# A change to a kernel

A Trainium2 kernel in raw Bass. Each change is traced through the code before it is run; then its result is given, and at the end why.

## The inputs

From the reference program:

~~~python
D_MODEL = 2048
BATCH = 1
SEQ = 256
DEPTH = 1
CTX_LEN = 256
GRID_W = 64
GLA_HEADS = 4
GLA_V_WIDTH = D_MODEL // 2
GLA_K_WIDTH = GLA_V_WIDTH // 2
GLA_HEAD_K = GLA_K_WIDTH // GLA_HEADS
GLA_HEAD_V = GLA_V_WIDTH // GLA_HEADS
GLA_GATE_RANK = 16
GLA_GATE_TEMP = 16.0
GLA_CHUNK = 64
HY_WIDTH = D_MODEL // 2
HY_EMB_DIM = 33
HY_FILTER_HIDDEN = 64
HY_N_INNER = 2
HY_FAST_DECAY = 0.3
HY_SLOW_DECAY = 1.5
HY_DECAY_TARGET = 1e-2
FFN_HIDDEN = ((8 * D_MODEL // 3 + 255) // 256) * 256
NORM_EPS = 1e-6
IN_SIZES = (GLA_K_WIDTH, GLA_K_WIDTH, GLA_V_WIDTH, GLA_GATE_RANK, GLA_GATE_RANK,
            GLA_V_WIDTH, 3 * HY_WIDTH, 2 * D_MODEL)
IN_WIDTH = sum(IN_SIZES)
IN_OFFSETS = tuple(sum(IN_SIZES[:i + 1]) for i in range(len(IN_SIZES) - 1))
CTX_COL_START = IN_SIZES[0]
CTX_COL_END = sum(IN_SIZES[:5])
kernel_name = "hybrid_gla_hyena_dit_layer"
~~~

The reference program's inputs, by name, type and shape:

~~~text
x: float32 [1, 256, 2048]
c: float32 [1, 2048]
ctx: float32 [1, 256, 2048]
c_ctx: float32 [2048]
w_ada: float32 [1, 2048, 12288]
b_ada: float32 [1, 12288]
norm_pre_mix: float32 [1, 2048]
norm_post_mix: float32 [1, 2048]
norm_pre_ffn: float32 [1, 2048]
norm_post_ffn: float32 [1, 2048]
w_in: float32 [1, 2048, 10272]
gla_wg_f: float32 [1, 16, 512]
gla_bg_f: float32 [1, 512]
gla_wg_b: float32 [1, 16, 512]
gla_bg_b: float32 [1, 512]
gla_norm: float32 [1, 256]
hy_short_w: float32 [1, 3, 3072]
hy_short_b: float32 [1, 3072]
hy_emb_w: float32 [1, 33, 64]
hy_emb_b: float32 [1, 64]
hy_mlp_w: float32 [1, 2, 64, 64]
hy_mlp_b: float32 [1, 2, 64]
hy_freq: float32 [1, 3, 64]
hy_out_w: float32 [1, 64, 2048]
hy_skip: float32 [1, 1024]
p_gla: float32 [1, 1024, 2048]
p_hy: float32 [1, 1024, 2048]
w_out: float32 [1, 2048, 2048]
ffn_gate: float32 [1, 2048, 5632]
ffn_up: float32 [1, 2048, 5632]
ffn_down: float32 [1, 5632, 2048]
~~~

## The kernel

This version passes the check below. Parts that the changes do not touch are left out, as marked.

~~~python
import math
from contextlib import ExitStack
import numpy as np
import concourse.bass as bass
from concourse import mybir
D, SEQ, CTX = 2048, 256, 256
HEADS, DK, DV, RANK = 4, 128, 256, 16
KW_, VW_ = HEADS * DK, HEADS * DV
CHUNK, TEMP = 64, 16.0
HY, EMB, HID = 1024, 33, 64
FFN = 5632
EPS = 1e-6
P = 128
KD = D // P
# ... lines 15 to 18 left out
K_ID, K_ONE, K_TRI, K_TRC, K_REL, K_FWD = 0, 128, 256, 640, 896, 1408
K_SEL = K_FWD + 1024
K_END = K_SEL + 32
def layer(nc, x, c, ctxt, c_ctx, w_ada, b_ada, n_pre_mix, n_post_mix, n_pre_ffn, n_post_ffn, w_in,
# ... lines 23 to 27 left out
    MUL, ADD, SUB = ALU.mult, ALU.add, ALU.subtract
    es = ExitStack()
    with es:
        def sem(name):
            return es.enter_context(nc.semaphore(name))
        KB = 1024
        O_RAW, O_HI, O_A2, O_ACC, O_GB = 0, 32 * KB, 48 * KB, 56 * KB, 64 * KB
        O_HX, O_RC, O_M, O_C = 72 * KB, 104 * KB, 136 * KB, 192 * KB
        O_COL = O_C + K_END * 4
# ... lines 37 to 49 left out
        acc = at("acc", O_ACC, [P, D])
        grow = at("grow", O_GB, [P, D])
# ... lines 52 to 111 left out
        pa = at("pa", O_M + 38 * KB, [P, 2, SEQ])
# ... lines 113 to 119 left out
        hf = at("hf", O_M, [P, FFN // P, SEQ])
        ft = at("ft", O_M + 44 * KB, [P, 4, 512])
# ... lines 122 to 125 left out
        col1 = at("col1", O_COL, [P, P])
        col2 = at("col2", O_COL + 512, [P, 112])
        modc = at("modc", O_COL + 960, [P, 6, KD])
# ... lines 129 to 134 left out
        ones = cp[:, K_ONE:K_ONE + P]
# ... lines 136 to 141 left out
        B_SH1, B_SC1, B_SH2, B_SC2, N_MIX, N_FFN = 32, 48, 64, 80, 96, 112
        G_NORM, SH_W, SH_B, SKIP, L_B, L_F = 0, 2, 74, 98, 106, 109
        ps = es.enter_context(nc.psum_tensor("ps", [P, 4096], f32))
        def bank(b, n=1):
            return ps[:, 512 * b:512 * (b + n)]
        def halves(b, part):
            return bank(b, 2).rearrange("p (t h n) -> p t h n", t=2, h=2)[:, :, part, :]
        kk_dram = nc.dram_tensor("kk_dram", [P, 4 * HY], f32, kind="Internal").ap()
        s_const = sem("s_const")
        s_vec = sem("s_vec")
        s_zero = sem("s_zero")
        s_x, s_ctx = sem("s_x"), sem("s_ctx")
        s_rms, s_norm = sem("s_rms"), sem("s_norm")
        s_lrw, s_tri = sem("s_lrw"), sem("s_tri")
        s_win = sem("s_win")
        ada_in = [sem(f"ada_in{i}") for i in range(3)]
        ada_mm, ada_rows = sem("ada_mm"), sem("ada_rows")
        ada_cols, ada_mod = sem("ada_cols"), sem("ada_mod")
        turned, evt_done, hx_done = sem("turned"), sem("evt_done"), sem("hx_done")
        flt_pe, flt_dve = sem("flt_pe"), sem("flt_dve")
        spec_pe, spec_act = sem("spec_pe"), sem("spec_act")
        kv_pe, kv_ev = sem("kv_pe"), sem("kv_ev")
        s_id, s_vec1 = sem("s_id"), sem("s_vec1")
        t_sem = {e: sem(f"start_{e}") for e in "pda"}
        w_in_s = [sem(f"w_in{i}") for i in range(RING)]
        hi_done, lo_done, mm_done = sem("hi_done"), sem("lo_done"), sem("mm_done")
        ev_act, ev_dve, gate_done = sem("ev_act"), sem("ev_dve"), sem("gate_done")
        x_sem = {e: sem(f"step_{e}") for e in "pda"}
        a2_in = [sem(f"a2_in{i}") for i in range(2)]
        a2_done = sem("a2_done")
        s_wgz, s_kks, s_kkl, s_inv = sem("s_wgz"), sem("s_kks"), sem("s_kkl"), sem("s_inv")
# ... lines 173 to 182 stand in the diff
        y_sq, y_row, y_sum = sem("y_sq"), sem("y_row"), sem("y_sum")
        s_out = sem("s_out")
        c_act, c_dve, c_pe = sem("c_act"), sem("c_dve"), sem("c_pe")
        NKV = 24
# ... lines 187 to 190 left out
        UNITS = [(None, "kv", u % 3, u // 3, False) for u in range(NKV)]
        UNITS += [(n, kind, i, q, q == cnt - 1) for n, (kind, i, cnt) in enumerate(GROUPS)
                  for q in range(cnt)]
        NM = len(UNITS)
        NG = FFN // 256
        NF = 8 * NG
# ... lines 197 to 210 left out
        STEPS = [("lrsum", 0, 25, "apd"), ("decay", 1, 30, "pad"), ("ctxw", 0, 32, "pad"),
                 ("ctxs", 0, 34, "pa"), ("decay", 0, 37, "pad"), ("kstate", 0, 39, "pad"),
                 ("kturn", 0, 41, "pad")]
        for h in range(HEADS):
# ... lines 215 to 226 stand in the diff
        def steps_at(u):
            return [n for n, s in enumerate(STEPS) if s[2] == u]
        def upto(table, engine, n):
            return sum(engine in s[-1] for s in table[:n + 1])
        def enter_step(eng, me, table, sems, n):
            order = table[n][-1]
            k = order.index(me)
            for e in (order[:k] if k else "pda"):
# ... lines 235 to 243 stand in the diff
        START += [("sine", i, "pda") for i in range(3)] + [("filt", 0, "pd")]
        def startno(name, i=0):
            return next(n for n, s in enumerate(START) if s[:2] == (name, i))
        NB = 8
# ... lines 248 to 268 left out
        def _(sp):
# ... lines 270 to 288 left out
            def weight_load(uu):
                if uu == 5:
                    sp.wait_ge(t_sem["p"], upto(START, "p", startno("filt")))
# ... lines 292 to 313 left out
            with sp.Fori(0, NG // 2) as it:
                for j in range(16):
                    w3 = (gate3, up3)[j // 4 % 2]
                    sp.wait_ge(mm_done, it * 16 + (NM + j - RING + 1))
                    sp.dma_start(raw[:, (NM + j) % RING, :].rearrange("p (k n) -> p k n", k=4),
                                 w3[:, 4 * (j % 4):4 * (j % 4) + 4,
                                    bass.ds(it * 512 + 256 * (j // 8), 256)]
                                 ).then_inc(w_in_s[(NM + j) % RING], 16)
            with sp.Fori(0, FFN // P // 4) as it:
                for j in range(8):
                    sp.wait_ge(mm_done, it * 8 + (NM + NF + j - RING + 1))
                    sp.dma_start(raw[:, (NM + NF + j) % RING, :],
                                 w_down[bass.ds(it * 512 + P * (j // 2), P),
                                        1024 * (j % 2):1024 * (j % 2) + 1024]
                                 ).then_inc(w_in_s[(NM + NF + j) % RING], 16)
# ... lines 329 to 335 left out
        def _(pool):
# ... lines 337 to 347 left out
            def a2_load(a):
                if a >= 2:
                    pool.wait_ge(a2_done, a - 1)
                r = a % 32
                c0 = D * A2_CHUNK[a // 32] + 1024 * (r % 2)
# ... lines 353 to 381 stand in the diff
        def _(act):
            mine = [0]
            def link(ins):
                mine[0] += 1
                ins.then_inc(c_act, 1)
                act.wait_ge(c_act, mine[0])
# ... lines 388 to 398 left out
            def start_step(name, i=0):
                enter_step(act, "a", START, t_sem, startno(name, i))
                done = t_sem["a"]
                if name == "turn":
                    act.wait_ge(s_zero, 3)
                    nc.scalar.activation(cs, col1[:, 0:2 * KD].rearrange("p (a k) -> p a k", a=2),
# ... lines 405 to 407 left out
            def square(t):
                act.wait_ge(s_ctx if t >= 2 else s_x, 16)
                link(nc.scalar.activation(junk[:], toks[:, t, :], ACT.Square,
# ... lines 411 to 475 left out
            def evac(n):
# ... lines 477 to 487 left out
                else:
# ... lines 489 to 492 left out
                    nc.scalar.activation(evc[:], halves(b, 1), ACT.Copy).then_inc(ev_act, 1)
# ... lines 494 to 498 left out
            def step(n):
                name, i, _, order = STEPS[n]
                enter_step(act, "a", STEPS, x_sem, n)
                done = x_sem["a"]
# ... lines 503 to 533 left out
                elif name == "uturn":
                    nc.scalar.activation(ut[:].rearrange("p a n -> p (a n)"), bank(0, 4), ACT.Copy
                                         ).then_inc(done, 1)
            for uu in range(NKV + 3, NM):
# ... lines 538 to 543 left out
                for n in steps_at(done):
                    if "a" in STEPS[n][3]:
# ... lines 546 to 555 left out
            for t in range(2):
# ... lines 557 to 559 left out
                if t == 0:
                    for uu in (NM, NM + 1):
                        first_high(uu)
            act.wait_ge(j_act, 3)
            nc.scalar.activation(st[:, 24:26], st[:, 22:24], ACT.Sqrt, bias=eps[:, 0:1],
                                 scale=1.0 / D).then_inc(j_act, 1)
            for uu in (NM + 2, NM + 3):
# ... lines 567 to 572 stand in the diff
                                     bias=modc[:, 5, j:j + 1], scale=modc[:, 4, j:j + 1]
                                     ).then_inc(n_act, 1)
            def high_at(base_u, j, slot, it=None, per=16):
                uu = base_u + j
                off = 0 if it is None else it * per
                use = 0 if it is None else it * (per // RING * 16)
# ... lines 579 to 582 left out
            with act.Fori(0, NG // 2) as it:
                for j in range(4, 20):
                    high_at(NM, j, j % 4, it)
                    if j in (10, 18):
                        k = (j - 10) // 8
                        act.wait_ge(mm_done, it * 16 + (NM + 8 * k + 8))
                        act.wait_ge(f_dve, it * 2 + (k + 1))
                        nc.scalar.activation(ft[:, 0].rearrange("p (t n) -> p t n", t=2),
                                             halves(4 * k, 1), ACT.Copy)
                        nc.scalar.activation(ft[:, 1].rearrange("p (t n) -> p t n", t=2),
                                             halves(4 * k + 2, 1), ACT.Copy).then_inc(f_act, 1)
                    if j in (11, 19):
                        k = (j - 11) // 8
                        act.wait_ge(f_add, it * 2 + (k + 1))
                        nc.scalar.activation(ft[:, 2], ft[:, 2], ACT.Silu).then_inc(f_silu, 1)
            def hidden_high(kt_i, slot, it=None):
                if kt_i >= 4:
                    if it is None:
                        act.wait_ge(mm_done, NM + NF + 2 * (kt_i - 3))
                    else:
                        act.wait_ge(mm_done, it * 8 + (NM + NF + 2 * (kt_i - 3)))
                src = hf[:, kt_i, :] if it is None else \
                    hf[:, bass.ds(it * 4 + kt_i, 1), :].rearrange("p a n -> p (a n)")
                nc.scalar.activation(hs[:, slot, 0:256], src, ACT.Copy).then_inc(hs_hi, 1)
            act.wait_ge(f_dve, 2)
            for k in range(2):
                hidden_high(k, k)
            for j in range(4, 8):
                if j % 2 == 0:
                    hidden_high(j // 2, j // 2)
                high_at(NM + NF, j, j % 4)
# ... lines 614 to 633 left out
        def _(dve):
            mine = [0]
            V = nc.vector
            def link(ins):
                mine[0] += 1
                ins.then_inc(c_dve, 1)
                dve.wait_ge(c_dve, mine[0])
# ... lines 641 to 643 left out
            def start_step(name, i=0):
                enter_step(dve, "d", START, t_sem, startno(name, i))
                done = t_sem["d"]
                if name == "turn":
                    if i == 0:
                        V.tensor_copy(col1[:], bank(4)[:, 0:P]).then_inc(done, 1)
# ... lines 650 to 714 left out
            def kv_evac(b, idx):
# ... lines 716 to 729 left out
                V.tensor_tensor(dst, bank(idx % 4), part, ADD).then_inc(kv_ev, 1)
# ... lines 731 to 768 left out
            def evac(n):
# ... lines 770 to 776 left out
                elif kind in ("g", "mg"):
                    if kind == "g":
                        dve.wait_ge(x_sem["p"], upto(STEPS, "p", stepno("ctxs")))
                    dst = (g if kind == "g" else mg)[:, 2 * i:2 * i + 2]
                    V.tensor_tensor(dst, halves(b, 0), evc[:], ADD).then_inc(ev_dve, 1)
                elif kind == "zh":
# ... lines 783 to 786 left out
                    for t in range(2):
                        j = 2 * i + t
                        ins = V.tensor_scalar(dst[:, t], evc[:, t], taps(1, j),
                                              col2[:, SH_B + j:SH_B + j + 1], MUL, ADD)
                    rows = lambda a, t: a[:, t].rearrange("p (r w) -> p r w", w=64)
                    link(ins)
                    for k, a, z in ((0, slice(1, 64), slice(0, 63)), (2, slice(0, 63), slice(1, 64))):
                        for t in range(2):
                            d = rows(dst, t)[:, :, a]
                            ins = V.scalar_tensor_tensor(d, rows(evc, t)[:, :, z], taps(k, 2 * i + t),
                                                         d, MUL, ADD)
                        if k == 0 or part == 2:
                            link(ins)
# ... lines 800 to 803 left out
                elif kind == "p":
                    dve.wait_ge(gate_done, 16)
                    V.tensor_tensor(pa[:], halves(b, 0), evc[:], ADD)
                    link(V.tensor_tensor(pb[:], halves(b + 2, 0), evh[:], ADD))
                    V.tensor_tensor(pa[:], pa[:], mg[:, 2 * i:2 * i + 2], MUL)
                    link(V.tensor_tensor(pb[:], pb[:], mg[:, KD + 2 * i:KD + 2 * i + 2], MUL))
                    link(V.tensor_tensor(pa[:], pa[:], pb[:], ADD))
                    link(V.tensor_copy(mer[:, 2 * i:2 * i + 2, 0:256], pa[:]))
                    V.tensor_tensor(mer[:, 2 * i:2 * i + 2, 256:512], pa[:],
                                    mer[:, 2 * i:2 * i + 2, 0:256].bitcast(f32), SUB
                                    ).then_inc(ev_dve, 1)
            def gated(i):
                dve.wait_ge(mm_done, last_unit(N_GRP["w"][i]) + 1)
                if i == 0:
                    dve.wait_ge(x_sem["d"], upto(STEPS, "d", stepno("row")))
                for t in range(2):
                    if t:
                        dve.wait_ge(w_sq, i + 1)
                    V.tensor_tensor(yt[:, t, 1024 * i:1024 * (i + 1)], bank(4 * i + 2 * t, 2),
                                    grow[:, 1024 * i:1024 * (i + 1)], MUL).then_inc(j_dve, 1)
            def a2(a):
                r = a % 32
                dve.wait_ge(a2_in[a % 2], 16 * (a // 2 + 1))
                src, dst = a2raw[:, a % 2, :], acc[:, 1024 * (r % 2):1024 * (r % 2 + 1)]
# ... lines 828 to 837 stand in the diff
                    V.scalar_tensor_tensor(dst, src, cs[:, 0, r // 2:r // 2 + 1], dst, MUL, ADD
                                           ).then_inc(a2_done, 1)
            def step(n):
                name, i, _, order = STEPS[n]
                enter_step(dve, "d", STEPS, x_sem, n)
                done = x_sem["d"]
                if name == "lrsum":
                    V.memset(lr[32:33, :], 1.0)
                    V.tensor_copy(lr[0:32, :], bank(0)[0:32, :]).then_inc(done, 1)
# ... lines 847 to 857 stand in the diff
                elif name == "row":
                    dve.wait_ge(s_row[1], 16)
                    V.tensor_tensor(grow[:], grow[:], acc[:], MUL).then_inc(done, 1)
                elif name == "decay":
# ... lines 862 to 887 left out
                elif name == "score":
                    for k in range(3):
                        for d in range(2):
# ... lines 891 to 894 left out
                            ins = V.scalar_tensor_tensor(sn[:, d, k, :], prev,
                                                         ex[:, d, ch // 2, 1, at_:at_ + 1],
                                                         ps[:, 256 * r:256 * (r + 1)], MUL, ADD)
# ... lines 898 to 906 left out
                elif name == "onorm":
# ... lines 908 to 911 left out
                    elif i == 2:
                        dve.wait_ge(done, upto(STEPS, "d", n - 1))
                        for e in range(2):
                            ins = V.tensor_tensor(o4[:, :, e, :], o4[:, :, e, :], ssq[:], MUL)
                    else:
                        dve.wait_ge(done, upto(STEPS, "d", n - 1))
# ... lines 918 to 922 left out
                elif name == "dft":
# ... lines 924 to 929 left out
                    link(V.tensor_tensor(tf[:, 3], bank(1), kr, MUL))
                    V.tensor_tensor(kr, tf[:, 0], tf[:, 1], SUB)
                    V.tensor_tensor(ki, tf[:, 2], tf[:, 3], ADD).then_inc(done, 1)
                elif name == "idft":
                    dve.wait_ge(ev_dve, N_GRP["zh"][-1] + 1)
                    for k in range(4):
                        ch = 4 * i + k
                        ins = V.scalar_tensor_tensor(yhy[:, ch, :], u_[:, ch, :],
                                                     col2[:, SKIP + ch:SKIP + ch + 1],
                                                     ps[:, 256 * k:256 * (k + 1)], MUL, ADD)
                    link(ins)
                    V.tensor_tensor(yhy[:, 4 * i:4 * i + 4], yhy[:, 4 * i:4 * i + 4],
                                    x0[:, 4 * i:4 * i + 4], MUL).then_inc(done, 1)
                elif name == "cut":
                    src, dst = ((ot, ohl), (yhy, yhl))[i]
                    link(V.tensor_copy(dst[:, :, 0:256], src[:]))
                    V.tensor_tensor(dst[:, :, 256:512], src[:], dst[:, :, 0:256].bitcast(f32), SUB
                                    ).then_inc(done, 1)
            for uu in range(NKV + 3, NM):
                unit_low(uu)
                for a in a2_at(uu):
                    a2(a)
# ... lines 952 to 957 left out
                for n in steps_at(done):
                    if "d" in STEPS[n][3]:
# ... lines 960 to 962 left out
            V.tensor_tensor(st[:, 16:18], st[:, 12:14], st[:, 14:16], ADD).then_inc(j_sum, 1)
            dve.wait_ge(j_act, 1)
            link(V.reciprocal(st[:, 20:22], st[:, 18:20]))
            dve.wait_ge(s_x1, 16)
            dve.wait_ge(j_dve, 4)
# ... lines 968 to 976 stand in the diff
                cols = slice(1024 * k, 1024 * (k + 1))
# ... lines 978 to 983 stand in the diff
                    dve.wait_ge(hi_done, NM + j // 4 + 1)
                    cut_low(NM + j // 4)
                dve.wait_ge(n_act, j + 1)
                if j == 0:
                    dve.wait_ge(mm_done, NM)
# ... lines 989 to 1022 stand in the diff
                    hf[:, bass.ds(it * 4 + kt_i, 1), :].rearrange("p a n -> p (a n)")
                V.tensor_tensor(hs[:, slot, 256:512], src, hs[:, slot, 0:256].bitcast(f32), SUB
                                ).then_inc(hs_lo, 1)
            for k in range(2):
                hidden_low(k, k)
            for j in range(4, 8):
                if j % 2 == 0:
                    hidden_low(j // 2, j // 2)
                low_at(NM + NF + j)
            with dve.Fori(0, (FFN // P - 4) // 4) as it:
                for j in range(8, 16):
                    if j % 2 == 0:
                        hidden_low(j // 2, j // 2 % 4, it)
                    low_at(NM + NF + j, it, 8)
            def scaled_row(t, half):
                cols = slice(1024 * half, 1024 * (half + 1))
                V.tensor_tensor(yo[:, t, cols], bank(4 * t + 2 * half, 2), grow[:, cols], MUL
                                ).then_inc(y_row, 1)
            def finish_tile(t):
                dve.wait_ge(y_sq, 2 * t + 2)
                V.tensor_tensor(st[:, 32 + t:33 + t], st[:, 28 + 2 * t:29 + 2 * t],
                                st[:, 29 + 2 * t:30 + 2 * t], ADD).then_inc(y_sum, 1)
                if t:
                    scaled_row(1, 1)
                dve.wait_ge(e_act, t + 1)
                link(V.reciprocal(st[:, 12 + t:13 + t], st[:, 34 + t:35 + t]))
                dve.wait_ge(y_row, 2 * t + 2)
                for half in range(2):
# ... lines 1051 to 1056 stand in the diff
            scaled_row(0, 1)
            finish_tile(0)
            dve.wait_ge(y_sq, 3)
            scaled_row(1, 0)
            finish_tile(1)
        @block.tensor
        def _(pe):
            mm, turn = nc.tensor.matmul, nc.tensor.transpose
            def start_step(name, i=0):
# ... lines 1066 to 1075 left out
                elif name == "sine":
                    w, v = (embw[:], ztile[:]) if i == 0 else (mlpw[:, i - 1, :], hdn[:, (i - 1) % 2, :])
                    mm(ps[0:HID, 2048:2304], w, v, start=True, stop=True).then_inc(done, 1)
                elif name == "filt":
                    pe.wait_ge(s_win, 32)
                    for k in range(4):
                        ins = mm(bank(k), hdn[:, 0, 0:P], outw[:, 512 * k:512 * (k + 1)], start=True,
                                 stop=True)
                    ins.then_inc(done, 1)
            def filter_part(m):
# ... lines 1086 to 1088 left out
                mm(bank(7), hdn[:, 0, P:2 * P], outw[:, c0:c0 + 512], start=True, stop=True
# ... lines 1090 to 1123 left out
            def rank_products(m):
# ... lines 1125 to 1128 left out
                for q in range(4):
                    k = 4 * m + q
                    ins = mm(bank(7)[32 * q:32 * q + 32, :].rearrange("p (t n) -> p t n", t=4),
# ... lines 1132 to 1134 left out
            def tile_products(b, uu, c0, feat, k, first, last):
                mm(bank(b), hi[:, uu % 4, c0:c0 + P], feat[:, k, :], start=first, stop=False)
                return mm(bank(b)[:, 0:256], lo[:, uu % RING, c0:c0 + P], feat[:, k, 0:256],
                          start=False, stop=last)
            def token_products(b, feat, t, k, uu, c0, first, last):
                h_, l_ = feat[:, k, P * t:P * (t + 1)], feat[:, k, 256 + P * t:256 + P * (t + 1)]
                w_h, w_l = hi[:, uu % 4, c0:c0 + 512], lo[:, uu % RING, c0:c0 + 512]
                mm(bank(b), h_, w_h, start=first, stop=False)
                mm(bank(b), h_, w_l, start=False, stop=False)
                return mm(bank(b), l_, w_h, start=False, stop=last)
# ... lines 1145 to 1156 left out
            def unit(uu):
                n, kind, i, q, _ = UNITS[uu]
                b = banks_of(n)
                if q == 0:
                    if n >= 2:
                        pe.wait_ge(ev_dve, n - 1)
                        pe.wait_ge(ev_act, n - 1)
# ... lines 1164 to 1170 stand in the diff
                        k = 4 * q + kq
                        for t in range(2):
                            ins = tile_products(b + t, uu, 256 * kq + P * t, hx, k, k == 0,
                                                k == KD - 1)
# ... lines 1175 to 1181 left out
                else:
                    if i == 0:
                        pe.wait_ge(ev_dve, N_GRP["p"][q // 2] + 1)
                    for t in range(2):
                        for s in range(2):
                            ins = token_products(b + 2 * t + s, mer, t, q, uu, 512 * s, q == 0,
                                                 q == KD - 1)
                ins.then_inc(mm_done, 1)
            def step(n):
                name, i, _, order = STEPS[n]
                enter_step(pe, "p", STEPS, x_sem, n)
                done = x_sem["p"]
                if name == "lrsum":
                    pe.wait_ge(kv_ev, 12 * NB)
# ... lines 1196 to 1205 stand in the diff
                                     stop=True)
                elif name == "decay":
                    if i:
                        pe.wait_ge(s_wgz, 64)
                    for t in range(2):
                        for d in range(2):
                            ins = mm(bank(2 * t + d), lr[:, 256 * i + P * t:256 * i + P * (t + 1)],
                                     wgz[:, 512 * d:512 * (d + 1)], start=True, stop=True)
                elif name == "ctxw":
                    pe.wait_ge(s_tri, 16)
                    for d in range(2):
                        for t in range(2):
                            far = 1 - t if (t == 0) == (d == 0) else None
                            cols = slice(512 * d, 512 * (d + 1))
                            ins = mm(bank(2 * d + t), tri[d], lac[:, t, cols], start=True,
                                     stop=far is None)
                            if far is not None:
                                ins = mm(bank(2 * d + t), tri[2], lac[:, far, cols], start=False,
                                         stop=True)
                elif name == "ctxs":
                    for d in range(2):
                        for h in range(HEADS):
                            r = 4 * d + h
                            for t in range(2):
                                ins = mm(ps[:, 256 * r:256 * (r + 1)],
# ... lines 1231 to 1233 left out
                elif name == "kstate":
                    for d in range(2):
                        for t in range(2):
                            ins = mm(bank(2 * d + t), trc[d], la[:, t, 512 * d:512 * (d + 1)],
# ... lines 1238 to 1252 left out
                elif name == "score":
                    for half in (1, 0):
# ... lines 1255 to 1263 left out
                        for d in range(2 if half else 0):
                            for t in range(2):
                                c0 = 1536 + 256 * d + P * t
                                mm(ps[:, c0:c0 + P], kh[:, d, t, :], qq[:, d, t, 0, :],
# ... lines 1268 to 1270 left out
                elif name == "mix":
                    for e in range(2):
                        for d in range(2):
                            for t in range(2):
                                mm(ps[:, 256 * e + P * t:256 * e + P * (t + 1)],
                                   vl[:, t, DV * i + P * e:DV * i + P * (e + 1)], sm[:, d, t, :],
                                   start=(e == d == t == 0), stop=False)
                        for d in range(2):
                            for ch in range(4):
# ... lines 1280 to 1283 left out
                                ins = mm(ps[:, c0:c0 + 64], s_,
# ... lines 1285 to 1288 left out
                elif name == "uturn":
# ... lines 1290 to 1294 left out
                elif name == "dft":
                    f, half = i // 2, i % 2
                    for ri in range(2):
                        for t in range(2):
                            ins = mm(bank(ri), fwd[:, t, 256 * ri + P * f:256 * ri + P * (f + 1)],
                                     ut[:, t, 512 * half:512 * (half + 1)], start=(t == 0),
                                     stop=(t == 1))
                elif name == "idft":
                    pe.wait_ge(s_inv, 16)
                    for k in range(4):
                        ch = 4 * i + k
                        for m in range(4):
                            ins = mm(ps[:, 256 * k:256 * (k + 1)],
# ... lines 1308 to 1313 stand in the diff
                return ins
            start_step("turn", 0)
            start_step("turn", 1)
            for i in range(3):
# ... lines 1318 to 1343 left out
                    if b in SPEC_AFTER and idx in SPEC_AFTER[b]:
                        spectrum(SPEC_AFTER[b][idx])
            for uu in range(NKV, NM):
                unit(uu)
# ... lines 1348 to 1363 stand in the diff
                        pe.wait_ge(n_dve, 4 * q + kq + 1)
                    for t in range(2):
                        ins = tile_products(4 * k + 2 * up + t, NM + j, 256 * kq + P * t, hx2,
                                            4 * q + kq, q == kq == 0, 4 * q + kq == KD - 1)
                ins.then_inc(mm_done, 1)
            for j in range(KD):
# ... lines 1370 to 1380 left out
                if j in (7, 11):
                    ffn_unit(j // 4 - 1)
            for j in range(2, 8):
                ffn_unit(j)
# ... lines 1385 to 1393 stand in the diff
                    pe.wait_ge(hs_lo, (kt_i + 1) if it is None else it * 4 + (kt_i + 1))
                    for half in range(2):
                        uu = NM + NF + 2 * kt_i + half
                        pe.wait_ge(lo_done, (uu + 1) if it is None else it * 8 + (uu + 1))
                        for t in range(2):
                            for s in range(2):
                                ins = token_products(4 * t + 2 * half + s, hs, t, kt_i % 4,
# ... lines 1401 to 1407 stand in the diff
            down(range(FFN // P - 4, FFN // P - 2))
            def last_products(t, half):
                for kt_i in (FFN // P - 2, FFN // P - 1):
                    pe.wait_ge(hs_lo, kt_i + 1)
                    pe.wait_ge(lo_done, NM + NF + 2 * kt_i + half + 1)
                    for s in range(2):
                        ins = token_products(4 * t + 2 * half + s, hs, t, kt_i % 4,
                                             NM + NF + 2 * kt_i + half, 512 * s, False,
# ... lines 1416 to 1422 left out
def constants():
# ... lines 1424 to 1447 left out
    tt = np.concatenate([step, np.ones(1, f)])[:, None]
# ... lines 1449 to 1489 left out
~~~

## The check

Each version is built for the chip and then run in the instruction-level simulator with its race detector on. The run must end, and the outputs must be finite and agree with the reference within bounds. A version can fail by a data race, a semaphore race, a deadlock, NaN or inf, wrong values, a read of memory that it has not written, or a refusal by the build. The simulator fills memory that was never written with NaN and refuses most reads of bytes that still belong to an earlier tile. The race detector takes semaphore waits and drains, with what follows from them, as order. Queue order serves between TensorE's matmuls and transposes, except in the row-tile case below; on another engine it does not order a compute instruction's write after an earlier compute instruction's read, whatever the distance. It also counts as data races, when nothing orders them, two engines on one PSUM bank and 32-partition quadrant, reads included; two matmuls from different row tiles of one tiling mode into one bank and quadrant; and two Pool instructions in which different Q7 cores both read or both write the same 16 partitions, the cores being counted from each operand's start partition. A wait on an engine's compute instruction covers its earlier compute instructions. Most reads of SBUF or PSUM bytes last written under another tensor's name are refused, padding included.

## Change 1, to the kernel above

~~~diff
--- before.py
+++ after.py
@@ -173,10 +173,11 @@
         s_row = [sem(f"s_row{i}") for i in range(4)]
         s_x1 = sem("s_x1")
         j_act, j_dve, j_pe = sem("j_act"), sem("j_dve"), sem("j_pe")
+        j_cols, j_mod = sem("j_cols"), sem("j_mod")
         j_sum, j_xn, w_sq = sem("j_sum"), sem("j_xn"), sem("w_sq")
         n_pe, n_act, n_dve = sem("n_pe"), sem("n_act"), sem("n_dve")
         f_act, f_add, f_up = sem("f_act"), sem("f_add"), sem("f_up")
-        f_silu, f_dve = sem("f_silu"), sem("f_dve")
+        f_silu, f_dve, s_grow = sem("f_silu"), sem("f_dve"), sem("s_grow")
         hs_hi, hs_lo = sem("hs_hi"), sem("hs_lo")
         e_act, e_dve = sem("e_act"), sem("e_dve")
         y_done = sem("y_done")
@@ -215,12 +216,11 @@
             STEPS += [("cum", h, 43 + 8 * h, "pad"), ("score", h, 46 + 8 * h, "pd"),
                       ("mix", h, 49 + 8 * h, "pa")]
         STEPS += [("sumsq", 0, 76, "pda"), ("onorm", 0, 78, "d"), ("onorm", 1, 80, "d"),
-                  ("onorm", 2, 82, "d"), ("onorm", 3, 84, "d"), ("uturn", 0, 87, "pa"),
-                  ("red", 0, 89, "pd")]
-        STEPS += [("dft", i, 93 + 5 * i, "pd") for i in range(4)]
-        STEPS += [("red", 1, 110, "pd"), ("idft", 0, 114, "pd"), ("idft", 1, 118, "pd"),
-                  ("cut", 0, 124, "d"), ("cut", 1, 130, "d"), ("red", 2, 150, "pd"),
-                  ("row", 0, 154, "d")]
+                  ("onorm", 2, 82, "d"), ("onorm", 3, 84, "d"), ("uturn", 0, 87, "pa")]
+        STEPS += [("dft", i, 93 + 5 * i, "pd") for i in range(3)]
+        STEPS += [("red", 0, 106, "pd"), ("dft", 3, 108, "pd"), ("idft", 0, 114, "pd"),
+                  ("idft", 1, 118, "pd"), ("cut", 0, 124, "d"), ("cut", 1, 130, "d"),
+                  ("red", 1, 152, "pd"), ("row", 0, 158, "d")]
         PLACE = {(0, 0): 0, (0, 2): 1, (1, 1): 2, (1, 2): 3, (0, 1): 4, (1, 0): 5}
         def stepno(name, i=0):
             return next(n for n, s in enumerate(STEPS) if s[:2] == (name, i))
@@ -235,9 +235,9 @@
                 v = upto(table, e, n if k else n - 1)
                 if v and (k or e != me):
                     eng.wait_ge(sems[e], v)
-        A2_CHUNK = [3, 4, 2, 5]
-        A2_AT = ([27 + int(1.8 * a) for a in range(32)] + [92 + int(0.5 * a) for a in range(32)]
-                 + [112 + int(1.1 * a) for a in range(32)] + [158 + int(1.95 * a) for a in range(32)])
+        A2_CHUNK = [3, 2, 4, 5]
+        A2_AT = ([27 + int(2.45 * a) for a in range(32)] + [110 + int(1.25 * a) for a in range(32)]
+                 + [162 + int(1.6 * a) for a in range(32)])
         def a2_at(u):
             return [a for a, v in enumerate(A2_AT) if v == u]
         START = [("turn", 0, "pda"), ("turn", 1, "pd")]
@@ -353,29 +353,31 @@
                 pool.dma_start(a2raw[:, a % 2, :], ada[:, r // 2, c0:c0 + 1024]
                                ).then_inc(a2_in[a % 2], 16)
             pool.wait_ge(kv_ev, 12 * NB)
-            for a in range(32):
+            for a in range(25):
                 a2_load(a)
             for e in "pda":
                 pool.wait_ge(x_sem[e], upto(STEPS, e, stepno("onorm", 3)))
             pool.wait_ge(s_kks, 16)
             pool.dma_start(kk2[:].rearrange("p a b n -> p (a b n)"), kk_dram).then_inc(s_kkl, 16)
             pool.dma_start(inv[:], k_inv.rearrange("k p n -> p k n")).then_inc(s_inv, 16)
-            for a in range(32, 64):
+            for a in range(25, 34):
                 a2_load(a)
             pool.wait_ge(x_sem["d"], upto(STEPS, "d", stepno("dft", 3)))
             pool.dma_start(grow[:], b_ada[:, 2 * D:3 * D].broadcast_to([P, D])).then_inc(s_row[0], 16)
-            for a in range(64, 96):
+            for a in range(34, 64):
                 a2_load(a)
-            pool.wait_ge(x_sem["p"], upto(STEPS, "p", stepno("red", 2)))
+            pool.wait_ge(x_sem["p"], upto(STEPS, "p", stepno("red", 1)))
             pool.dma_start(acc[:], n_post_mix.broadcast_to([P, D])).then_inc(s_row[1], 16)
-            for a in range(96, 116):
+            for a in range(64, 87):
                 a2_load(a)
             pool.wait_ge(ev_dve, N_GRP["w"][0])
             pool.dma_start(x1[:], x.rearrange("(t p) n -> p t n", p=P)).then_inc(s_x1, 16)
-            for a in range(116, 128):
+            for a in range(87, 96):
                 a2_load(a)
             pool.wait_ge(j_dve, 4)
             pool.dma_start(grow[:], b_ada[:, 5 * D:6 * D].broadcast_to([P, D])).then_inc(s_row[2], 16)
+            for a in range(96, 128):
+                a2_load(a)
             pool.wait_ge(j_pe, 1)
             pool.dma_start(acc[:], n_post_ffn.broadcast_to([P, D])).then_inc(s_row[3], 16)
         @block.scalar
@@ -567,6 +569,8 @@
                 first_high(uu)
             for j in range(KD):
                 act.wait_ge(n_pe, j + 1)
+                if j == 0:
+                    act.wait_ge(j_mod, 1)
                 if j >= 2:
                     act.wait_ge(n_dve, j - 1)
                 nc.scalar.activation(evt2[:, j % 2, :], bank(4 + j % 4)[:, 0:256], ACT.Identity,
@@ -828,10 +832,12 @@
                 if r < 2:
                     if a == 0:
                         dve.wait_ge(kv_ev, 12 * NB)
-                    elif 32 <= a < 96:
-                        dve.wait_ge(x_sem["p"], upto(STEPS, "p", stepno("red", a // 32 - 1)))
+                    elif 32 <= a < 64:
+                        dve.wait_ge(x_sem["p"], upto(STEPS, "p", stepno("red", 0)))
+                    elif 64 <= a < 96:
+                        dve.wait_ge(x_sem["d"], upto(STEPS, "d", stepno("row")))
                     elif a >= 96:
-                        dve.wait_ge(x_sem["d"], upto(STEPS, "d", stepno("row")))
+                        dve.wait_ge(j_cols, 1)
                     V.tensor_scalar(dst, src, cs[:, 0, 0:1], None, MUL).then_inc(a2_done, 1)
                 else:
                     dve.wait_ge(a2_done, a - 1)
@@ -847,11 +853,6 @@
                 elif name == "red" and i == 0:
                     V.tensor_tensor(modc[:, 5, :], bank(0)[:, 0:KD], col1[:, B_SH2:B_SH2 + KD], ADD
                                     ).then_inc(done, 1)
-                elif name == "red" and i == 1:
-                    link(V.tensor_tensor(modc[:, 4, :], bank(0)[:, 0:KD], col1[:, B_SC2:B_SC2 + KD],
-                                         ADD))
-                    V.scalar_tensor_tensor(modc[:, 4, :], modc[:, 4, :], 1.0,
-                                           col1[:, N_FFN:N_FFN + KD], ADD, MUL).then_inc(done, 1)
                 elif name == "red":
                     dve.wait_ge(s_row[0], 16)
                     V.tensor_tensor(grow[:], bank(0, 4), grow[:], ADD).then_inc(done, 1)
@@ -968,9 +969,10 @@
             for t in range(2):
                 V.scalar_tensor_tensor(x1[:, t, :], yt[:, t, :], st[:, 20 + t:21 + t],
                                        x1[:, t, :], MUL, ADD).then_inc(j_dve, 1)
-            dve.wait_ge(j_pe, 1)
-            dve.wait_ge(s_row[2], 16)
-            V.tensor_tensor(grow[:], bank(0, 4), grow[:], ADD).then_inc(f_up, 2)
+            dve.wait_ge(j_cols, 1)
+            link(V.tensor_tensor(modc[:, 4, :], bank(0)[:, 0:KD], col1[:, B_SC2:B_SC2 + KD], ADD))
+            V.scalar_tensor_tensor(modc[:, 4, :], modc[:, 4, :], 1.0, col1[:, N_FFN:N_FFN + KD], ADD,
+                                   MUL).then_inc(j_mod, 1)
             dve.wait_ge(j_act, 4)
             link(V.reciprocal(st[:, 26:28], st[:, 24:26]))
             for k in range(2):
@@ -978,6 +980,8 @@
                 for t in range(2):
                     ins = V.tensor_scalar(xn[:, t, cols], x1[:, t, cols], st[:, 26 + t:27 + t],
                                           None, MUL)
+                    if t == k == 0:
+                        ins.then_inc(f_dve, 1)
                 ins.then_inc(j_xn, 1)
             for j in range(KD):
                 if j % 4 == 2:
@@ -989,34 +993,43 @@
                 link(V.tensor_copy(hx2[:, j, 0:256], evt2[:, j % 2, :]))
                 V.tensor_tensor(hx2[:, j, 256:512], evt2[:, j % 2, :],
                                 hx2[:, j, 0:256].bitcast(f32), SUB).then_inc(n_dve, 1)
-            dve.wait_ge(s_row[3], 16)
-            dve.wait_ge(f_up, 2)
-            V.tensor_tensor(grow[:], grow[:], acc[:], MUL).then_inc(f_dve, 1)
             def low_at(uu, it=None, per=16):
                 dve.wait_ge(hi_done, (uu + 1) if it is None else it * per + (uu + 1))
                 cut_low(uu)
-            with dve.Fori(0, NG // 2) as it:
+            def gate_up(it, j):
+                low_at(NM + j, it)
+                if j in (10, 18):
+                    k = (j - 10) // 8
+                    dve.wait_ge(f_act, it * 2 + (k + 1))
+                    V.tensor_tensor(ft[:, 2].rearrange("p (t n) -> p t n", t=2), halves(4 * k, 0),
+                                    ft[:, 0].rearrange("p (t n) -> p t n", t=2), ADD
+                                    ).then_inc(f_add, 1)
+                    V.tensor_tensor(ft[:, 3].rearrange("p (t n) -> p t n", t=2),
+                                    halves(4 * k + 2, 0),
+                                    ft[:, 1].rearrange("p (t n) -> p t n", t=2), ADD
+                                    ).then_inc(f_up, 1)
+                if j in (11, 19):
+                    k = (j - 11) // 8
+                    dve.wait_ge(f_silu, it * 2 + (k + 1))
+                    dve.wait_ge(f_up, it * 2 + (k + 1))
+                    V.tensor_tensor(hf[:, bass.ds(it * 4 + 2 * k, 2), :],
+                                    ft[:, 2].rearrange("p (t n) -> p t n", t=2),
+                                    ft[:, 3].rearrange("p (t n) -> p t n", t=2), MUL
+                                    ).then_inc(f_dve, 1)
+            for it in range(8):
                 for j in range(4, 20):
-                    low_at(NM + j, it)
-                    if j in (10, 18):
-                        k = (j - 10) // 8
-                        dve.wait_ge(f_act, it * 2 + (k + 1))
-                        V.tensor_tensor(ft[:, 2].rearrange("p (t n) -> p t n", t=2),
-                                        halves(4 * k, 0),
-                                        ft[:, 0].rearrange("p (t n) -> p t n", t=2), ADD
-                                        ).then_inc(f_add, 1)
-                        V.tensor_tensor(ft[:, 3].rearrange("p (t n) -> p t n", t=2),
-                                        halves(4 * k + 2, 0),
-                                        ft[:, 1].rearrange("p (t n) -> p t n", t=2), ADD
-                                        ).then_inc(f_up, 1)
-                    if j in (11, 19):
-                        k = (j - 11) // 8
-                        dve.wait_ge(f_silu, it * 2 + (k + 1))
-                        dve.wait_ge(f_up, it * 2 + (k + 3))
-                        V.tensor_tensor(hf[:, bass.ds(it * 4 + 2 * k, 2), :],
-                                        ft[:, 2].rearrange("p (t n) -> p t n", t=2),
-                                        ft[:, 3].rearrange("p (t n) -> p t n", t=2), MUL
-                                        ).then_inc(f_dve, 1)
+                    gate_up(it, j)
+                    if j % 4 == 1:
+                        a2(96 + 4 * it + j // 4 - 1)
+            with dve.Fori(8, NG // 2 - 1) as it:
+                for j in range(4, 20):
+                    gate_up(it, j)
+            for j in range(4, 20):
+                gate_up(NG // 2 - 1, j)
+                if j == 14:
+                    dve.wait_ge(j_pe, 1)
+                    dve.wait_ge(s_row[2], 16)
+                    V.tensor_tensor(grow[:], bank(0, 4), grow[:], ADD).then_inc(s_grow, 1)
             def hidden_low(kt_i, slot, it=None):
                 dve.wait_ge(hs_hi, (kt_i + 1) if it is None else it * 4 + (kt_i + 1))
                 src = hf[:, kt_i, :] if it is None else \
@@ -1051,6 +1064,9 @@
                     cols = slice(1024 * half, 1024 * (half + 1))
                     V.scalar_tensor_tensor(yo[:, t, cols], yo[:, t, cols], st[:, 12 + t:13 + t],
                                            x1[:, t, cols], MUL, ADD).then_inc(e_dve, 1)
+            dve.wait_ge(s_row[3], 16)
+            dve.wait_ge(s_grow, 1)
+            link(V.tensor_tensor(grow[:], grow[:], acc[:], MUL))
             dve.wait_ge(y_done, 1)
             scaled_row(0, 0)
             dve.wait_ge(y_sq, 1)
@@ -1164,7 +1180,7 @@
                     if kind == "p" and i == 0:
                         for e in "pda":
                             if e != "p":
-                                pe.wait_ge(x_sem[e], upto(STEPS, e, len(STEPS) - 1))
+                                pe.wait_ge(x_sem[e], upto(STEPS, e, stepno("red", 1)))
                 pe.wait_ge(lo_done, uu + 1)
                 if kind in ("q", "g", "zh", "mg"):
                     for kq in range(4):
@@ -1196,10 +1212,8 @@
                     ins = mm(bank(0)[0:32, :], sel, lrq[:], start=True, stop=True)
                 elif name == "red":
                     pe.wait_ge(a2_done, 32 * (i + 1))
-                    if i < 2:
-                        for j in range(KD):
-                            ins = mm(bank(0)[:, j:j + 1], acc[:, P * j:P * (j + 1)], ones[:, 0:1],
-                                     start=True, stop=True)
+                    if i == 0:
+                        ins = column_sums()
                     else:
                         for q in range(4):
                             ins = mm(bank(q), ones, acc[:, 512 * q:512 * (q + 1)], start=True,
@@ -1308,6 +1322,11 @@
                                      kk2[:, m % 2, m // 2, P * ch:P * (ch + 1)], inv[:, m, :],
                                      start=(m == 0), stop=(m == 3))
                 ins.then_inc(done, 1)
+            def column_sums():
+                for j in range(KD):
+                    ins = mm(bank(0)[:, j:j + 1], acc[:, P * j:P * (j + 1)], ones[:, 0:1],
+                             start=True, stop=True)
+                return ins
             def head_squares():
                 for e in range(2):
                     ins = mm(bank(3)[:, 0:SEQ], ones, o2[:, e, :], start=(e == 0), stop=(e == 1))
@@ -1348,16 +1367,14 @@
                 for n in steps_at(uu):
                     if "p" in STEPS[n][3]:
                         step(n)
-            pe.wait_ge(a2_done, 128)
+            pe.wait_ge(a2_done, 96)
             pe.wait_ge(ev_act, N_GRP["w"][0] + 1)
             pe.wait_ge(j_dve, 2)
-            for q in range(4):
-                ins = mm(bank(q), ones, acc[:, 512 * q:512 * (q + 1)], start=True, stop=True)
-            ins.then_inc(j_pe, 1)
+            column_sums().then_inc(j_cols, 1)
             def ffn_unit(j, it=None):
                 k, up, q = j // 8, j // 4 % 2, j % 4
-                if j % 8 == 0:
-                    pe.wait_ge(f_up, k + 1 if it is None else it * 2 + (k + 3))
+                if j % 8 == 0 and it is not None:
+                    pe.wait_ge(f_up, it * 2 + (k + 1))
                 pe.wait_ge(lo_done, NM + j + 1 if it is None else it * 16 + (NM + 16 + j + 1))
                 for kq in range(4):
                     if it is None and j < 4:
@@ -1385,9 +1402,17 @@
             pe.wait_ge(n_act, KD)
             for j in range(8, 16):
                 ffn_unit(j)
-            with pe.Fori(0, NG // 2 - 1) as it:
+            with pe.Fori(0, NG // 2 - 2) as it:
                 for j in range(16):
                     ffn_unit(j, it)
+            for j in range(16):
+                ffn_unit(j, NG // 2 - 2)
+                if j == 11:
+                    pe.wait_ge(a2_done, 128)
+                    pe.wait_ge(f_up, NG - 1)
+                    for q in range(4):
+                        ins = mm(bank(q), ones, acc[:, 512 * q:512 * (q + 1)], start=True, stop=True)
+                    ins.then_inc(j_pe, 1)
             def down(kts, it=None):
                 for kt_i in kts:
                     off = 0 if it is None else it
@@ -1401,7 +1426,8 @@
                                                      uu, 512 * s, kt_i == 0,
                                                      kt_i == FFN // P - 1)
                         ins.then_inc(mm_done, 1)
-            pe.wait_ge(f_up, NG + 2)
+            pe.wait_ge(f_up, NG)
+            pe.wait_ge(s_grow, 1)
             down(range(4))
             with pe.Fori(0, FFN // P // 4 - 2) as it:
                 down(range(4, 8), it)
~~~

### Trace

1. The hunks in order.
- New semaphores `j_cols`, `j_mod`, `s_grow`.
- STEPS: `red 0` moves to unit 106, the old `red 1` goes, the `grow` reduction becomes `red 1` at 152, `row` moves to 158.
- `A2_CHUNK = [3, 2, 4, 5]`; `A2_AT` has 96 entries: 27..102, 110..148, 162..211.
- Pool: `a2_load` ranges are cut at 25, 34, 64, 87, 96; loads 96..127 follow the `s_row[2]` load.
- ScalarE: waits on `j_mod` before reading `modc`.
- `a2`: waits per chunk changed.
- DVE `red 1` branch for `modc[:, 4]` removed.
- DVE after the `x1` update: reads `bank(0)` after `j_cols`, writes `modc[:, 4]`; the `f_up += 2` goes.
- DVE: `f_dve` increment on the first `xn` write.
- DVE: `grow * acc` removed; FFN loop split into 8 unrolled trips with `a2`, a `Fori(8, 10)` and a last trip reading `bank(0, 4)`.
- DVE: `grow * acc` placed before `scaled_row`.
- PE: the "p" wait ends at `red 1`; `column_sums`; `j_cols`; `f_up` waits; the `j_pe` reduction inside the last FFN trip; `s_grow` wait.

2. Constants: NG = 5632 / 256 = 22, NG // 2 = 11, NF = 176.

3. `f_up` counts. The first increment of 2 is gone, so `f_up` = g + 1 after group g = 2·it + k. The DVE wait `it * 2 + (k + 1)` equals g + 1 and names its own add. PE `ffn_unit(j, it)` handles group 2·it + 2 + k and waits for `it * 2 + (k + 1)`, the evacuation of the group two back, which used the same banks: it = 0, k = 0 gives 1; it = 9, k = 1 gives 20. The final wait `NG` = 22 is reached. The counts agree.

4. `j_cols` and `bank(0)`. PE writes `bank(0)` after `a2_done >= 96`, `ev_act` and `j_dve >= 2`, which cover the `gated(0)` reads of banks 0..3. DVE reads it after `j_cols`, then increments `j_mod`. With `it is None` the `f_up` wait is dropped: does `ffn_unit(0)` overwrite `bank(0)` before that read? It waits `n_dve >= 4 * q + kq + 1` first, and `n_dve` comes from later DVE instructions, so the read is covered. Group 1 on banks 4..7 follows `pe.wait_ge(n_act, KD)`.

5. `f_dve` moved to the `xn` write with t = k = 0. That instruction carries no second increment, since `j_xn` goes on t = 1. The count still starts at 1. ScalarE group 0 waits `f_dve >= 1`, then writes `ft` at O_M + 44 KB after `mm_done >= NM + 8`. Those units waited on `n_dve` up to 16, so all DVE work up to the `hx2` loop precedes the `ft` writes, as it did before.

6. `acc` hand-overs. Chunk 0 ends at unit 102; PE `red 0` at 106 waits `a2_done >= 32`. `a2(32)` at 110 waits for PE `red 0`. Chunk 1 ends at 148; `red 1` waits 64. Pool loads `n_post_mix` after PE `red 1`; `row` reads it after `s_row[1]`; `a2(64)` at 162 waits `row`. `a2(96)` waits `j_cols`. The last reduction waits `a2_done >= 128`, and the `n_post_ffn` load waits `j_pe`. The final `grow * acc` waits `s_row[3]` and `s_grow`. Every write of `acc` follows its last reader. Chunk order matches use: 3 to `modc[:, 5]`, 2 to `grow`, 4 to `modc[:, 4]`, 5 to the last `grow`.

7. Unrolled `a2` indices: j = 5, 9, 13, 17 give `96 + 4 * it + 0..3`, so 96..127 over it = 0..7, each once. Whether `a2raw` shares bytes with `hf` or another FFN buffer is in lines left out.

8. Pool order. Loads 25.. wait behind `onorm 3` (unit 84); a = 25 is due at 27 + 61 = 88. Load 34 waits `dft 3` (108), due at 112. Load 87 waits `ev_dve >= N_GRP["w"][0]`, due at 162 + 36 = 198; the unit numbering of the "w" groups and NM are left out. Loads 96.. follow `j_dve >= 4`, met before the FFN. No cycle shows here. The PE "p" wait now ends at `red 1`, and `row` touches no PSUM.

9. The last reduction on PE, at it = 9, j = 11. Banks 0..3 last held group 20. The wait `f_up >= 21` names the DVE adds of group 20, which waited `f_act >= 21`, so both readers are done. The wait can be met: DVE trip 10 reaches j = 10 needing `hi_done` up to NM + 171, and ScalarE's group-20 copy needs `mm_done >= NM + 168`, while PE stands at NM + 172. The `down` matmuls on banks 0..3 wait `s_grow`. The DVE read sits at j = 14, after `low_at(NM + 174)`, and PE's j = 11 needs only `lo_done >= NM + 172`; no cycle.

10. Other engines on banks 0..3 during the DVE `bank(0, 4)` read. ScalarE at j = 18 reads banks 4..7; PE at j = 12..15 writes banks 6, 7. The banks are disjoint.

11. Semaphore identity, `act.wait_ge(f_dve, 2)` after the ScalarE loop, before `hidden_high(0..)` reads `hf[:, 0:4]`. ScalarE already waited `f_dve >= 22` at g = 21, which covers groups up to 20. Unchanged in effect.

12. The PE "p" wait once covered `row`. Does a later `yt` or `grow` use lose order? `gated(0)` waits `x_sem["d"]` for `row` itself. Pool's `s_row[2]` load into `grow` waits `j_dve >= 4`, covering the four `gated` reads. The DVE add at j = 14 waits `s_row[2]`. The final multiply is linked before `scaled_row(0, 0)`.

13. Same-engine hazards of the new DVE lines. `modc[:, 4]` is written, linked, then rewritten in place. `a2(96)` and `a2(97)` write `acc` halves whose last DVE writes, a = 94 and 95, are covered through `a2_done >= 96` on PE and `j_cols`. `a2raw` slots are refilled after `a2_done >= a - 1`. In `gate_up` the add writes `ft[:, 2]` after `f_act`, and ScalarE waited `f_dve` for the previous multiply, so the write follows that read.

14. `steps_at` with `red 0` at 106 between `dft 2` (103) and `dft 3` (108), all on `bank(0)`. `enter_step` makes the first engine wait for all others on step n − 1, which orders the bank. The list stays sorted by unit. `dve.Fori(8, NG // 2 - 1)` starts above 0; the Trainium skill does not say how the builder treats this, and the expressions in `it` give 8 and 9 as intended.

15. Weighing. No printed line leaves a count unmet or an access unordered. The riskiest new access is the PE write of banks 0..3 inside the last FFN trip, closed by `pe.wait_ge(f_up, NG - 1)` before it and `pe.wait_ge(s_grow, 1)` after it. The open points in left-out lines are the placement of `a2raw`, now live during the FFN, and the value of NM against the last `A2_AT` entry 211; the first would show as a race, the second as a deadlock. The forecast is a pass.

Verdict before the run: it passes the check (chance of passing: 62 in 100).

### Result

The version passed the check. It also gave the right result on a Trainium2 chip.

## Why change 1 passed

A near version deadlocked:

~~~text
DeadlockException: Deadlock detected!
simulate(): machine quiescent with 47 timeline(s) still parked — deadlock:
  core 0 I-1409: parked on SemWait { wait: SyncWait { sync_type: semaphore, id: 145, ant_name: Some("step_p"), wait_mode: sem_ge_imm, wait_value: Some(2), wait_reg: None }, receive_overhead_ns: 8 }
  core 0 I-3058: parked on SemWait { wait: SyncWait { sync_type: semaphore, id: 145, ant_name: Some("step_p"), wait_mode: sem_ge_imm, wait_value: Some(25), wait_reg: None }, receive_overhead_ns: 7 }
[cut]
~~~

From that version to this one:

~~~diff
--- before.py
+++ after.py
@@ -833,9 +833,9 @@
                     if a == 0:
                         dve.wait_ge(kv_ev, 12 * NB)
-                    elif a < 64:
+                    elif 32 <= a < 64:
                         dve.wait_ge(x_sem["p"], upto(STEPS, "p", stepno("red", 0)))
-                    elif a < 96:
+                    elif 64 <= a < 96:
                         dve.wait_ge(x_sem["d"], upto(STEPS, "d", stepno("row")))
-                    else:
+                    elif a >= 96:
                         dve.wait_ge(j_cols, 1)
                     V.tensor_scalar(dst, src, cs[:, 0, 0:1], None, MUL).then_inc(a2_done, 1)
~~~

The weak place is the first pair of each chunk in `a2`, under `if r < 2:`. Chunk 0 has a = 0 and a = 1. Only a = 0 takes `dve.wait_ge(kv_ev, 12 * NB)`; a = 1 must take no further wait, and `elif 32 <= a < 64:` ensures that.

In the near version `elif a < 64:` also caught a = 1. `A2_AT[1]` is 27 + int(2.45) = 29, so at unit 29 VectorE waited on `x_sem["p"]` for PE `red 0`, at unit 106. That step begins with `pe.wait_ge(a2_done, 32 * (i + 1))`, 32 increments that only VectorE's `a2` gives, and VectorE had given one. The rule comes from the code: a wait cannot name a step that needs later instructions of the waiting engine.

The message fits. PE steps up to `red 0` number 7 + 12 + 1 + 1 + 3 + 1 = 25, and I-3058 is parked on `step_p` for 25, likely this wait. I-1409 waits for 2, the count after `decay 1` at unit 30, likely ScalarE; PE never got there, since `decay 1` follows `unit(30)`, whose `pe.wait_ge(lo_done, uu + 1)` asks for 31, and VectorE stopped before `unit_low(30)`.

With the lower bound, a = 32 and 33 wait at units 110 and 111, after `red 0`.

The trace in hindsight. Step 6 decided it, placing each chunk's first write of `acc` after its last reader: `a2(32)` at 110 after `red 0` at 106, `a2(64)` at 162 after `row` at 158. It did not run a = 1, the index that the bound `32 <=` protects. Step 9 closed banks 0..3 with `f_up >= 21` and `s_grow`. Steps 7 and 8 rested on left-out lines (`a2raw` placement, NM), and step 14 on the builder's handling of `Fori(8, ...)`. The pass settles these three doubts: no race on `a2raw`, entry 211 is reached, and the loop builds.

To carry over. When waits are chosen by an `if`/`elif` chain over an index, run every index that enters the chain, including the second member of the first pair. Check that the step each wait names does not itself wait on increments the waiting engine issues later.
